# A change to a kernel

A Trainium2 kernel in raw Bass. Each change is traced through the code before it is run; then its result is given, and at the end why.

## The inputs

From the reference program:

~~~python
D_MODEL = 1024
BATCH = 1
SEQ = 128
DEPTH = 2
DEC_BATCH = 1
DEC_SEQ = 256
PAST_LEN = 128
GRID_W = 64
N_MIXERS = 2
N_HYENA_LAYERS = (DEPTH + 1) // 2
N_ATTN_LAYERS = DEPTH // 2
SHORT_CONV = 3
FILTER_HIDDEN = 64
N_BANDS = 16
POS_EMB_DIM = 1 + 2 * N_BANDS
DECAY_TARGET = 1e-2
FAST_DECAY_PCT = 0.3
SLOW_DECAY_PCT = 1.5
N_HEADS = 16
HEAD_DIM = D_MODEL // N_HEADS
WIN_ROWS = 8
WIN_COLS = 16
Q_BLOCK = 128
N_GROUPS = 4
EXPERTS_PER_GROUP = 4
N_EXPERTS = N_GROUPS * EXPERTS_PER_GROUP
TOP_K = 2
D_EXPERT = 512
DEEPNORM_ALPHA = (2 * DEPTH) ** 0.25
DEEPNORM_BETA = (8 * DEPTH) ** -0.25
LN_EPS = 1e-5
kernel_name = 'hybrid_hyena_natten_hmoe_diffusion_step'
~~~

The reference program's inputs, by name, type and shape:

~~~text
x_prompt: float32 [1, 128, 1024]
x_sample: float32 [1, 256, 1024]
cache_k: float32 [1, 1, 16, 128, 64]
cache_v: float32 [1, 1, 16, 128, 64]
c: float32 [1, 1024]
c_ctx: float32 [1024]
w_ada: float32 [2, 1024, 6144]
b_ada: float32 [2, 6144]
ln_g: float32 [2, 2, 1024]
ln_b: float32 [2, 2, 1024]
hy_w_in: float32 [1, 1024, 3072]
hy_b_in: float32 [1, 3072]
hy_conv_w: float32 [1, 3, 3072]
hy_conv_b: float32 [1, 3072]
hy_f_w1: float32 [1, 33, 64]
hy_f_b1: float32 [1, 64]
hy_f_w2: float32 [1, 64, 64]
hy_f_b2: float32 [1, 64]
hy_f_w3: float32 [1, 64, 2048]
hy_f_freq: float32 [1, 64]
hy_decay: float32 [1, 2048]
hy_d: float32 [1, 1024]
hy_w_out: float32 [1, 1024, 1024]
hy_b_out: float32 [1, 1024]
na_w_qkv: float32 [1, 1024, 3072]
na_b_qkv: float32 [1, 3072]
na_rpb: float32 [1, 16, 15, 31]
na_w_out: float32 [1, 1024, 1024]
na_b_out: float32 [1, 1024]
moe_w_group: float32 [2, 1024, 4]
moe_b_group: float32 [2, 4]
moe_w_expert: float32 [2, 1024, 16]
moe_b_expert: float32 [2, 16]
moe_w_up: float32 [2, 16, 1024, 1024]
moe_w_down: float32 [2, 16, 512, 1024]
~~~

## The kernel

This version passes the check below. Parts that the changes do not touch are left out, as marked.

~~~python
import math
from contextlib import ExitStack
import numpy as np
import concourse.bass as bass
from concourse import mybir
D = 1024
KT = D // 128
PROMPT, SAMPLE = 128, 256
TOK = PROMPT + SAMPLE
TT = TOK // 128
COND = [0, 1, 1]
DEPTH = 2
HEADS, DH = 16, 64
PAST = 128
GRID_W, ROWS, WIN_ROWS, WIN_COLS = 64, SAMPLE // 64, 8, 16
RPB_C = 2 * WIN_COLS - 1
RPB_H = (2 * WIN_ROWS - 1) * RPB_C
RPB_WIN = 5 * RPB_C + GRID_W
EXPERTS, GROUPS, PER_GROUP = 16, 4, 4
FE = 512
SLOT_TOK = 32
MAX_NB = TOK // SLOT_TOK
MAX_BLOCKS = 2 * TOK // SLOT_TOK + EXPERTS
FH, FEAT = 64, 33
ALPHA = (2 * DEPTH) ** 0.25
LN_EPS = 1e-5
PAD = TOK + 3
SEQ_AT = [(0, PROMPT, 1), (PROMPT, TOK, PROMPT + 2)]
# ... lines 29 to 42 stand in the diff
                  ("ada0c", 4), ("filt", 12), ("ada0d", 10), ("filtK", 12), ("gm0", 4), ("xm0", 8),
                  *[p for s in range(IN_W) for p in ((f"in_{s}", 4), (f"ada1_{s}", 4))],
                  ("ut", 6), ("dft", 12), ("inv", 8), ("out0", 6), ("gf0", 4), ("xf0", 8),
                  ("logit0", 1), ("rank0", 1), ("tok0", 6), ("gm1", 4), ("xm1", 8), ("qk", 16), ("v", 6), ("kout", 2), ("kctx", 2),
                  ("ot", 8), ("out1", 6), ("gf1", 4), ("xf1", 8), ("logit1", 1), ("rank1", 1), ("tok1", 6)]:
    G_AT[_name] = _at
    _at += _n
ADA_SEG = {0: [("ada0a", 0, 3), ("ada0b", 3, 2), ("ada0c", 5, 2), ("ada0d", 7, 5)],
           1: [(f"ada1_{s}", 2 * s, 2) for s in range(IN_W)]}
def ada_piece(l, n):
    return W_AT[f"ada1_{n // 2}"] + n % 2 if l == 1 else W_AT["ada0"] + n
# ... lines 54 to 61 left out
MC_PREF = MC_THR + MAX_NB
MC_IOTA = MC_PREF + 4
MC_ROW = MC_IOTA + SLOT_TOK
MC_COLS = MC_ROW + 1
def shape_constants():
# ... lines 67 to 73 left out
    cp, sp = tables(PROMPT)
    dft = np.concatenate([tiles(cs), tiles(ss), tiles(cs.T / SAMPLE), tiles(ss.T / SAMPLE),
                          cp, sp, cp.T / PROMPT, sp.T / PROMPT], axis=1).astype(np.float32)
    feats, ts = [], []
    for L in (PROMPT, SAMPLE):
# ... lines 79 to 82 left out
        feats.append(np.concatenate([t, np.cos(ang), -np.sin(ang)], axis=-1))
        ts.append(t[:, 0])
# ... lines 85 to 93 left out
    moe = np.zeros((128, MC_COLS), np.float32)
    moe[:, MC_TRI:MC_TRI + 128] = np.triu(np.ones((128, 128)), 1)
    moe[:, MC_ONES:MC_ONES + 128] = 1.0
    moe[:, MC_BEFORE:MC_BEFORE + 256] = np.tril(np.ones((16, 16)), -1).reshape(-1)
    moe[:, MC_THR:MC_THR + MAX_NB] = np.arange(MAX_NB) * SLOT_TOK
    moe[:, MC_PREF:MC_PREF + 4] = [4, 3, 2, 1]
    moe[:, MC_IOTA:MC_IOTA + SLOT_TOK] = np.arange(SLOT_TOK)
    moe[:, MC_ROW] = np.arange(128) % SLOT_TOK
    return {"k_ident": np.eye(128, dtype=np.float32), "k_dft": dft, "k_feat": feat, "k_cols": cols,
            "k_band": band, "k_moe": moe}
def build(nc, A, y_prompt, y_sample, new_k, new_v):
# ... lines 105 to 109 left out
    with ctx:
        origin = (nc.sbuf_base + 31) // 32 * 32
        def at(name, shape, offset, dt=f32):
            return nc.alloc_sbuf_tensor_at(name, shape, dt, offset=origin + offset)
        RA = RING * 16384
        RX0 = RA + 12288 + 12384
        RTOK = RX0 + 12384
        RK = RTOK + 12288
# ... lines 118 to 123 stand in the diff
        hdif = at("hdif", [128, 3, D], RA + 12288)
        feat = at("feat", [FEAT, TOK], RA)
        marg = at("marg", [FH, TOK], RA + 1536)
        mrnd = at("mrnd", [FH, TOK], RA + 3072)
        mh1 = at("mh1", [FH, TOK], RA + 4608)
        fw1 = at("fw1", [FEAT, FH], RA + 6144)
        fw2 = at("fw2", [FH, FH], RA + 6400)
        Y = at("Y", [128, 3, 2, D], RA)
# ... lines 132 to 140 stand in the diff
        V1 = at("V1", [128, 128], RX0 + 9728)
# ... lines 142 to 148 stand in the diff
        zt = at("zt", [128, 2, PAD + 1], RTOK)
        acc = at("acc", [128, 2, PAD + 1], RTOK + 2 * (PAD + 1) * 4)
        yT = at("yT", [128, KT, TOK], RTOK)
        decay = at("decay", [128, 3, 2 * D], RK)
        K = at("K", [128, 3, 2, D], RK)
        rows = at("rows", [128, 3, D], RK)
        rpb = at("rpb", [128, HEADS, RPB_WIN], RK)
        bm = at("bm", [128, 4, 256], RK + 14336)
        kraw = at("kraw", [128, D], RK + 18432)
        dft = at("dft", [128, DFT_COLS], RM)
        tmp = at("tmp", [128, 2, 512], RM + 10240)
        vctx = at("vctx", [128, D], RM)
        kctxT = at("kctxT", [128, KT, 128], RM + 4096)
        P = at("P", [128, 3, 384], RM + 8192)
        PT = at("PT", [128, 2, 384], RM + 12800)
        bv = at("bv", [128, D], RM + 8192)
        kst = at("kst", [128, D], RK + 20480)
        wr = at("wr", [128, KT, 20], RM)
# ... lines 167 to 178 left out
        R = at("R", [128, 64], RM + 2112)
# ... lines 180 to 182 left out
        NBi = at("NBi", [128, 33], RM + 3936, i32)
# ... lines 184 to 186 left out
        xgT = at("xgT", [128, 2, 4, SLOT_TOK], RM + 5888)
        xgs = at("xgs", [128, 256], RM + 6912)
        sa = at("sa", [128, 128], RM + 7936)
        he = at("he", [128, 128], RM + 8448)
        heT = at("heT", [128, 128], RM + 8960)
        ysb = at("ysb", [128, 256], RM + 9472)
        ohT = at("ohT", [128, TT, 128], RM + 10496)
        hot = at("hot", [128, TT, SLOT_TOK], RM + 12032)
# ... lines 195 to 200 stand in the diff
        gate = at("gate", [128, 2, D], o); o += 8192
        ident = at("ident", [128, 128], o); o += 512
        VT = at("VT", [128, 248], o); o += 992
        mod = [at(f"mod{l}", [128, 48, 2], o + 384 * l) for l in range(2)]; o += 768
        scond = at("scond", [128, KT, 32], o); o += 1024
# ... lines 206 to 211 left out
        sd = at("sd", [128, 3, TT], o); o += 64
        nmax = at("nmax", [128, 48], RK + 14016)
        den = at("den", [128, 48], o); o += 192
        credit = at("credit", [128, 8], o); o += 32
        assert origin + o <= nc.sbuf_usable_end, (origin + o, nc.sbuf_usable_end)
# ... lines 217 to 223 stand in the diff
        first_in, x_in, filt_in, rows_in, moe_in, att_in, dft_in = (
            sem(n) for n in ("first_in", "x_in", "filt_in", "rows_in", "moe_in", "att_in", "dft_in"))
        scond_ready, mod_ready, cond_cols = sem("scond_ready"), sem("mod_ready"), sem("cond_cols")
        cond_sum_ready = sem("cond_sum_ready")
        marg_ready, mh_ready, decay_ready, taps_ready = (
            sem(n) for n in ("marg_ready", "mh_ready", "decay_ready", "taps_ready"))
        dabs_ready, guards_ready, z_ready, z_used, u_ready, Y_ready = (
            sem(n) for n in ("dabs_ready", "guards_ready", "z_ready", "z_used", "u_ready", "Y_ready"))
        var_ready, sd_ready, mean_ready, norm_done, ln_done, dve_step = (
            sem(n) for n in ("var_ready", "sd_ready", "mean_ready", "norm_done", "ln_done", "dve_step"))
        ex_ready, ex_done, M_ready, nb_ready, idx_ready = (
            sem(n) for n in ("ex_ready", "ex_done", "M_ready", "nb_ready", "idx_ready"))
        s_ready, max_ready, p_ready, t_ready, pt_ready, pv_done, o_evac, bm_ready = (
            sem(n) for n in ("s_ready", "max_ready", "p_ready", "t_ready", "pt_ready", "pv_done", "o_evac", "bm_ready"))
        kv_out = sem("kv_out")
        spread_ready, spread_evac, wk_ready, acc_ready, acc_used = (
            sem(n) for n in ("spread_ready", "spread_evac", "wk_ready", "acc_ready", "acc_used"))
        y_out = sem("y_out")
        moe_sems = []
        for l in range(DEPTH):
            moe_sems.append({n: sem(f"{n}{l}") for n in (
                "oh_pair", "oh_moved", "oh_ready", "gathered", "xgs_ready", "xg_turned", "xgT_ready", "up_ready", "sa_ready",
# ... lines 246 to 254 stand in the diff
            eng.wait_ge(evacuated[g % 8], g // 8 + 1)
        def wait_all_evacuated(eng, end):
            for g in range(end - 8, end):
                wait_evacuated(eng, g)
        @block.sync
        def _(sp):
            def last_group(j):
                for l in range(DEPTH):
                    for seg, first, count in ADA_SEG[l]:
                        for n in range(count):
                            if ada_piece(l, first + n) == j:
                                return G_AT[seg] + ada_row(n)
                    if 0 <= j - W_AT[f"out{l}"] < OUT_W:
                        return G_AT[f"out{l}"] + OUT_W * (TT - 1) + j - W_AT[f"out{l}"]
                for s in range(IN_W):
                    if j == W_AT[f"in_{s}"]:
                        return G_AT[f"in_{s}"] + 3
# ... lines 272 to 279 stand in the diff
                    if m <= j < m + MOE_W:
                        sp.wait_ge(expert_done[l], (j - m) // 3 + 1)
                        return
                sp.wait_ge(group_ready, last_group(j) + 1)
# ... lines 284 to 307 stand in the diff
                load(W_AT["ada0"] + s, A["w_ada"][0][:, s * 512:(s + 1) * 512], 8)
            for s in range(IN_W):
                load(W_AT[f"in_{s}"], A["hy_w_in"][0][:, s * 512:(s + 1) * 512], 8)
                for n in range(2 * s, 2 * s + 2):
                    load(ada_piece(1, n), A["w_ada"][1][:, n * 512:(n + 1) * 512], 8)
            for s in range(OUT_W):
                load(W_AT["out0"] + s, A["hy_w_out"][0][:, s * 512:(s + 1) * 512], 8)
            experts(0)
            for s in range(QKV_W):
                load(W_AT["qkv"] + s, A["na_w_qkv"][0][:, s * 512:(s + 1) * 512], 8)
            for s in range(OUT_W):
                load(W_AT["out1"] + s, A["na_w_out"][0][:, s * 512:(s + 1) * 512], 8)
            experts(1)
            for t in range(TT):
                sp.wait_ge(ln_done, 3 * TT + t + 1)
                dst = y_prompt[0] if t == 0 else y_sample[0, (t - 1) * 128:t * 128, :]
                sp.dma_start(dst, x[:, t, :]).then_inc(y_out, 16)
            sp.wait_ge(y_out, 48)
        @block.gpsimd
        def _(pool):
            def row_to_all(dst, src, n):
                return pool.dma_start(dst, bass.AP(src.tensor, src.offset, [[0, 128], [1, n]]))
# ... lines 330 to 335 left out
                pool.dma_start(fcol[:, i:i + 1], A[n].rearrange("a (p o) -> p (a o)", o=1)).then_inc(filt_in, 16)
            row_to_all(dabs[:], A["hy_decay"], 2 * D).then_inc(filt_in, 16)
            pool.dma_start(dft[:], A["k_dft"]).then_inc(dft_in, 16)
            pool.dma_start(band[:], A["k_band"]).then_inc(dft_in, 16)
            pool.dma_start(tmp[0:1, :, :].rearrange("p a n -> p (a n)"), A["hy_d"]).then_inc(dft_in, 16)
            def load_rows(l, which, bias):
                if bias is not None:
                    row_to_all(rows[:, 0, :], bias, D).then_inc(rows_in, 16)
                row_to_all(rows[:, 1, :], A["ln_g"][l, which], D).then_inc(rows_in, 16)
                row_to_all(rows[:, 2, :], A["ln_b"][l, which], D).then_inc(rows_in, 16)
            def moe_side(l):
                S = moe_sems[l]
                pool.wait_ge(ln_done, TT * (2 * l + 1))
                pool.dma_start(wr[:, :, 0:4], A["moe_w_group"][l].rearrange("(k p) n -> p k n", p=128)).then_inc(moe_in, 16)
                pool.dma_start(wr[:, :, 4:20], A["moe_w_expert"][l].rearrange("(k p) n -> p k n", p=128)).then_inc(moe_in, 16)
# ... lines 351 to 359 stand in the diff
            pool.wait_ge(ln_done, TT * 2)
            for i in range(2):
                src = A["na_rpb_rev"]
                first = RPB_H - (WIN_ROWS - 3) * RPB_C - WIN_COLS - (RPB_WIN - 1) + i * RPB_C
                pool.dma_start(rpb[i * GRID_W:(i + 1) * GRID_W, :, :],
                               bass.AP(src.tensor, first, [[1, GRID_W], [RPB_H, HEADS], [1, RPB_WIN]])).then_inc(att_in, 16)
# ... lines 366 to 369 left out
            row_to_all(bv[:], A["na_b_qkv"][:, 2 * D:3 * D], D).then_inc(att_in, 16)
            pool.wait_ge(att_in, 80)
            pool.wait_ge(dft_in, 48)
            for n in range(2 * HEADS):
# ... lines 374 to 377 left out
                nc.gpsimd.tensor_tensor(
                    bm[:, n % 4, :].rearrange("p (r c) -> p r c", c=GRID_W),
                    bass.AP(win.tensor, win.offset, [list(win.ap[0]), [-RPB_C, ROWS], [-1, GRID_W]]),
                    band[:].unsqueeze(1).to_broadcast([128, ROWS, GRID_W]), ALU.add).then_inc(bm_ready, 1)
            pool.wait_ge(o_evac, 6)
            pool.wait_ge(kv_out, 32)
            load_rows(1, 0, A["na_b_out"])
            moe_side(1)
        @block.tensor
        def _(pe):
# ... lines 388 to 391 left out
            def mm(out, lhsT, rhs, first=True, last=True):
                return nc.tensor.matmul(out, lhsT, rhs, start=first, stop=last)
            def ada(l, seg):
                name, first, count = ADA_SEG[l][seg]
                for n in range(count + 1):
                    if n < count:
# ... lines 398 to 404 left out
                        last.then_inc(group_ready, 1)
                    if n >= 1:
# ... lines 407 to 411 left out
                        last.then_inc(group_ready, 1)
            def gates(name, l, first_col):
                for c in range(2):
                    for h in range(2):
# ... lines 416 to 420 left out
                        last.then_inc(group_ready, 1)
            def transpose_tiles(name, src, count):
                for j in range(count):
# ... lines 424 to 426 left out
                    last.then_inc(group_ready, 1)
            def to_tokens(name, src):
                for t in range(TT):
                    for h in range(2):
# ... lines 431 to 433 left out
                        last.then_inc(group_ready, 1)
            pe.wait_ge(first_in, 128)
            out = bank(0)
            nc.tensor.transpose(out[:, 0:128], V1[:], ident[:]).then_inc(group_ready, 1)
            out = bank(1)
            nc.tensor.transpose(out[:, 0:120], V2[0:120, :], ident[0:120, 0:120]).then_inc(group_ready, 1)
# ... lines 440 to 443 left out
            mm(bank(G_AT["mlp0"])[0:FH, 0:TOK], fw1[:], feat[:]).then_inc(group_ready, 1)
            ada(0, 1)
            pe.wait_ge(mh_ready, 1)
            mm(bank(G_AT["mlp1"])[0:FH, 0:TOK], fw2[:], mh1[:]).then_inc(group_ready, 1)
            ada(0, 2)
            pe.wait_ge(mh_ready, 2)
            for t in range(TT):
                for h in range(2):
                    for d in range(2):
                        mm(bank(G_AT["filt"] + 4 * t + 2 * h + d)[:, :], mh2[:, t * 128:(t + 1) * 128],
                           fw3[:, d * D + h * 512:d * D + (h + 1) * 512]).then_inc(group_ready, 1)
# ... lines 455 to 460 left out
            def spectrum(name, cos_src, sin_src):
                for q in range(3):
                    for h in range(2):
                        for r in range(2):
                            out = bank(G_AT[name] + 4 * q + 2 * h + r)
                            src = (cos_src, sin_src)[r]
# ... lines 467 to 473 left out
                            last.then_inc(group_ready, 1)
# ... lines 475 to 482 left out
            for s in range(IN_W):
# ... lines 484 to 486 left out
                for f in range(4):
# ... lines 488 to 490 left out
                    last.then_inc(group_ready, 1)
# ... lines 492 to 497 left out
            for j in range(KT):
# ... lines 499 to 507 left out
                last.then_inc(group_ready, 1)
            wait_all_evacuated(pe, G_AT["out0"])
            def project_out(l, src):
                for t in range(TT):
                    for h in range(OUT_W):
# ... lines 513 to 518 left out
                        last.then_inc(group_ready, 1)
            def moe(l):
                S = moe_sems[l]
                gates(f"gf{l}", l, 40)
                pe.wait_ge(ln_done, TT * (2 * l + 1))
# ... lines 524 to 530 left out
                last.then_inc(group_ready, 1)
# ... lines 532 to 540 left out
                last.then_inc(group_ready, 1)
                to_tokens(f"tok{l}", lambda j, t: hT[:, j, t * 128:(t + 1) * 128])
                wait_all_evacuated(pe, G_AT[f"tok{l}"] + 6)
                first = W_AT[f"moe{l}"]
                def gather():
                    for t in range(TT):
                        for j in range(4):
                            last = mm(ps[1][32 * j:32 * j + 32, 0:256], hot[:, t, :], tok[:, t, 256 * j:256 * j + 256],
                                      t == 0, t == TT - 1)
                    last.then_inc(S["gathered"], 1)
                def turn_gathered():
                    for c in range(2):
                        last = nc.tensor.transpose(ps[1][:, 256 + 128 * c:384 + 128 * c], xgs[:, 128 * c:128 * c + 128], ident[:])
                    last.then_inc(S["xg_turned"], 1)
                def combine(r, end=False):
                    for o in (0, 2, 1, 3):
                        t = (r + o % 2) % TT
                        last = mm(ps[2 + 2 * t + o // 2][:, 256 * (o % 2):256 * (o % 2) + 256],
                                  ohT[32 * o:32 * o + 32, t, :], ysb[32 * o:32 * o + 32, :], False,
                                  end and r == max(t, (t - 1) % TT))
                    return last
                def clear():
                    for b in range(2, 8):
                        mm(ps[b][:, :], ohT[:, 0, :], tok[:, 0, 0:512], True, False)
                pe.wait_ge(S["oh_ready"], 1)
                gather()
                pe.wait_ge(idx_ready, l + 1)
                for k in range(2):
                    for t in range(TT):
                        last = mm(ps[2 + k][:, t * 128:(t + 1) * 128], idxf[:, k, t:t + 1].to_broadcast([128, 128]), ident[:])
                pe.wait_ge(wk_ready, l + 1)
                for k in range(2):
                    for t in range(TT):
                        last = mm(ps[4 + k][:, t * 128:(t + 1) * 128], wk[:, k, t:t + 1].to_broadcast([128, 128]), ident[:])
                last.then_inc(spread_ready, 1)
                pe.wait_ge(S["xgs_ready"], 1)
                turn_gathered()
                pe.wait_ge(S["xgT_ready"], 1)
                pe.wait_ge(S["oh_ready"], 2)
                gather()
                pe.wait_ge(spread_evac, 4 * (l + 1))
                pe.wait_ge(S["ysb_ready"], 1)
# ... lines 583 to 629 stand in the diff
                pe.wait_ge(S["combined"], total * 3 + 1)
                combine(1, True).then_inc(S["combined"], 1)
                pe.wait_ge(S["combined"], total * 3 + 2)
                combine(2, True).then_inc(acc_ready, 1)
                pe.wait_ge(S["xgs_ready"], total + 2)
                pe.wait_ge(acc_used, 6 * (l + 1))
            project_out(0, yT)
            moe(0)
            pe.wait_ge(mod_ready, 2)
            gates("gm1", 1, 16)
            pe.wait_ge(ln_done, TT * 2)
            transpose_tiles("xm1", x, KT)
            wait_all_evacuated(pe, G_AT["qk"])
            for s in range(4):
                i = W_AT["qkv"] + s
                wait_weights(pe, i)
                w = w_view(i, 8, 512)
                for f in range(4):
                    out = bank(G_AT["qk"] + 4 * s + f)
                    for k in range(KT):
                        last = mm(out[:, 0:TOK], w[:, k, f * 128:(f + 1) * 128], hT[:, k, :], k == 0, k == KT - 1)
                    last.then_inc(group_ready, 1)
            for h in range(2):
                i = W_AT["qkv"] + 4 + h
                wait_weights(pe, i)
                w = w_view(i, 8, 512)
                for t in range(TT):
                    out = bank(G_AT["v"] + TT * h + t)
                    for k in range(KT):
                        last = mm(out[:, :], hT[:, k, t * 128:(t + 1) * 128], w[:, k, :], k == 0, k == KT - 1)
                    last.then_inc(group_ready, 1)
            pe.wait_ge(att_in, 80)
            for h in range(2):
                out = bank(G_AT["kout"] + h)
                for j in range(4):
                    last = nc.tensor.transpose(out[:, j * 128:(j + 1) * 128], kraw[:, (4 * h + j) * 128:(4 * h + j + 1) * 128], ident[:])
                last.then_inc(group_ready, 1)
            for h in range(2):
# ... lines 668 to 670 left out
                last.then_inc(group_ready, 1)
# ... lines 672 to 692 left out
            def weigh(u):
                t, h = divmod(u, HEADS)
                half = u // 8
                if u % 8 == 0 and half >= 3:
                    pe.wait_ge(o_evac, half - 2)
# ... lines 698 to 716 left out
            wait_all_evacuated(pe, G_AT["out1"])
# ... lines 718 to 720 left out
        def _(act):
# ... lines 722 to 724 left out
            act.dma_start(V1[112:128, :], A["na_b_qkv"][:, 0:2 * D].rearrange("a (f p) -> (a f) p", p=128)).then_inc(first_in, 16)
            act.dma_start(ident[:], A["k_ident"]).then_inc(first_in, 16)
# ... lines 727 to 734 left out
            def ada(l, seg, from_=0, to=ADA_W + 1):
                name, first, count = ADA_SEG[l][seg]
# ... lines 737 to 800 left out
            def moe(l):
# ... lines 802 to 812 left out
                def gathered(n):
                    act.wait_ge(S["gathered"], n)
                    nc.scalar.activation(xgs[:], ps[1][:, 0:256], ACT.Copy).then_inc(S["xgs_ready"], 1)
# ... lines 816 to 819 left out
                with act.Fori(0, total) as g:
                    act.wait_ge(S["up_ready"], g + 1)
                    nc.scalar.activation(sa[:], ps[0][:, 0:128], ACT.Silu).then_inc(S["sa_ready"], 1)
                    act.wait_ge(S["y_ready"], g + 1)
                    nc.scalar.activation(ysb[:], ps[0][:, 0:256], ACT.Copy).then_inc(S["ysb_ready"], 1)
# ... lines 825 to 830 left out
            for j in range(KT):
                g = G_AT["qk"] + KT + j
                wait_group(act, g)
                nc.scalar.activation(kT[:, j, :], ps[g % 8][:, 0:TOK], ACT.Identity,
                                     bias=VT[:, V_BQK + KT + j:V_BQK + KT + j + 1]).then_inc(evacuated[g % 8], 1)
# ... lines 836 to 874 left out
        def _(dve):
            v = nc.vector
            steps = [0]
            def link(ins):
                steps[0] += 1
                ins.then_inc(dve_step, 1)
                dve.wait_ge(dve_step, steps[0])
# ... lines 882 to 901 left out
            v.scalar_tensor_tensor(out=dabs[:], in0=dabs[:], scalar=-1.0, in1=dabs[:], op0=ALU.mult, op1=ALU.max).then_inc(dabs_ready, 1)
# ... lines 903 to 936 left out
            v.tensor_tensor(hsum[0:1, 1, :], hsum[0:1, 1, :], skip, ALU.add).then_inc(taps_ready, 1)
# ... lines 938 to 957 left out
            for n in range(24):
# ... lines 959 to 962 left out
                W = PAD - 2
# ... lines 964 to 967 left out
                dst = (x0T[:, j, 1:1 + W], uT[:, j, 1:1 + W], a[:, 1:1 + W])[part]
                v.scalar_tensor_tensor(out=dst, in0=z[:, 2:2 + W], scalar=tap[2], in1=a[:, 1:1 + W],
                                       op0=ALU.mult, op1=ALU.add).then_inc(z_used, 1)
                dve.wait_ge(z_used, n + 1)
                if part == 2:
                    ins = v.tensor_tensor(uT[:, j, 1:1 + W], uT[:, j, 1:1 + W], a[:, 1:1 + W], ALU.mult)
                    if j == KT - 1:
# ... lines 975 to 978 left out
            for n in range(6):
# ... lines 980 to 985 left out
                link(v.tensor_tensor(Y[:, q, 0, hs], uc[:, :], K[:, q, 0, hs], ALU.mult))
                v.tensor_tensor(Y[:, q, 1, hs], uc[:, :], K[:, q, 1, hs], ALU.mult).then_inc(evacuated[gc % 8], 1)
                link(v.tensor_tensor(tmp[:, 0, :], us[:, :], K[:, q, 1, hs], ALU.mult))
                v.tensor_tensor(tmp[:, 1, :], us[:, :], K[:, q, 0, hs], ALU.mult).then_inc(evacuated[(gc + 1) % 8], 1)
# ... lines 990 to 992 left out
                v.tensor_tensor(Y[:, q, 1, hs], Y[:, q, 1, hs], tmp[:, 1, :], ALU.add).then_inc(Y_ready, 1)
                dve.wait_ge(Y_ready, n + 1)
            for j in range(KT):
                g = G_AT["inv"] + j
                wait_group(dve, g)
                for a, b, at_ in SEQ_AT:
                    last = v.tensor_tensor(yT[:, j, a:b], ps[g % 8][:, a:b], x0T[:, j, at_:at_ + b - a], ALU.mult)
# ... lines 1000 to 1004 left out
                v.tensor_scalar_add(sd[:, 1, t:t + 1], mv[:, t, 1:2], LN_EPS).then_inc(var_ready, 1)
            def center(n, t):
                dve.wait_ge(sd_ready, TT * n + t + 1)
                link(v.reciprocal(sd[:, 0, t:t + 1], sd[:, 0, t:t + 1]))
                v.tensor_scalar(sd[:, 2, t:t + 1], mv[:, t, 0:1], sd[:, 0, t:t + 1], -1.0, ALU.mult, ALU.mult
                                ).then_inc(mean_ready, 1)
            def affine(n, t):
                dve.wait_ge(norm_done, TT * n + t + 1)
                link(v.tensor_tensor(x[:, t, :], x[:, t, :], rows[:, 1, :], ALU.mult))
                v.tensor_tensor(x[:, t, :], x[:, t, :], rows[:, 2, :], ALU.add).then_inc(ln_done, 1)
            def sum_and_norm(n, add_to_x):
                for t in range(TT):
                    add_to_x(t)
                    statistics(t)
                    if t > 0:
                        affine(n, t - 1)
                    center(n, t)
                affine(n, TT - 1)
                dve.wait_ge(ln_done, TT * (n + 1))
            def residual(l):
                dve.wait_ge(rows_in, 80 * l + 48)
                if l == 0:
                    dve.wait_ge(x_in, 32)
                def add_projection(t):
                    for h in range(OUT_W):
                        g = G_AT[f"out{l}"] + OUT_W * t + h
# ... lines 1031 to 1033 left out
                        v.tensor_tensor(buf, ps[g % 8][:, :], rows[:, 0, hs], ALU.add).then_inc(evacuated[g % 8], 1)
                        wait_evacuated(dve, g)
                        link(v.tensor_tensor(buf, buf, gate[:, COND[t], hs], ALU.mult))
                        link(v.scalar_tensor_tensor(out=x[:, t, hs], in0=x[:, t, hs], scalar=ALPHA, in1=buf,
                                                    op0=ALU.mult, op1=ALU.add))
                sum_and_norm(2 * l, add_projection)
            def first_of(dst, src, top):
                link(v.tensor_tensor(sc4[:], src, top.unsqueeze(2).to_broadcast([128, TT, 4]), ALU.is_equal))
                link(v.tensor_tensor(sc4[:], sc4[:], mc[:, MC_PREF:MC_PREF + 4].unsqueeze(1).to_broadcast([128, TT, 4]), ALU.mult))
                link(v.reduce_max(mx[:, 7, :], sc4[:], AX))
                link(v.tensor_tensor(dst, sc4[:], mx[:, 7, :].unsqueeze(2).to_broadcast([128, TT, 4]), ALU.is_equal))
            def moe(l):
# ... lines 1046 to 1051 left out
                v.tensor_tensor(Lg[:], ps[g % 8][:, 0:60].rearrange("p (t n) -> p t n", t=TT),
                                br[:].unsqueeze(1).to_broadcast([128, TT, 20]), ALU.add).then_inc(evacuated[g % 8], 1)
# ... lines 1054 to 1070 left out
                v.tensor_tensor(Msel[:], M1[:], M2[:], ALU.add).then_inc(M_ready, 1)
# ... lines 1072 to 1090 left out
                v.tensor_copy(NBi[:], nbase[:]).then_inc(nb_ready, 1)
# ... lines 1092 to 1100 left out
                def one_hot(n):
                    dve.wait_ge(S["oh_moved"], n + 1)
                    v.tensor_tensor(oh2[:].rearrange("p k t s -> p (k t) s"),
                                    mc[:, MC_IOTA:MC_IOTA + SLOT_TOK].unsqueeze(1).to_broadcast([128, 2 * TT, SLOT_TOK]),
                                    rel[:].unsqueeze(2).to_broadcast([128, 2 * TT, SLOT_TOK]), ALU.is_equal
# ... lines 1106 to 1110 left out
                    v.tensor_tensor(hot[:], oh2[:, 0, :, :], oh2[:, 1, :, :], ALU.add).then_inc(S["oh_ready"], 1)
                    dve.wait_ge(S["oh_ready"], n + 1)
# ... lines 1113 to 1116 left out
                link(v.tensor_reduce(mx[:, 3, :], ex[:, 0:12].rearrange("p (t g) -> p t g", t=TT), AX, ALU.add))
                link(v.tensor_scalar_add(mx[:, 4, :], ex[:, 12:15], 1.0))
                link(v.tensor_tensor(mx[:, 3, :], mx[:, 3, :], mx[:, 4, :], ALU.mult))
                link(v.reciprocal(wk[:, 0, :], mx[:, 3, :]))
                v.tensor_tensor(wk[:, 1, :], wk[:, 0, :], ex[:, 12:15], ALU.mult).then_inc(wk_ready, 1)
                v.tensor_copy(srow[:], mc[:, MC_ROW:MC_ROW + 1]).then_inc(S["srow_ready"], 1)
                dve.wait_ge(spread_ready, l + 1)
                for k in range(2):
                    v.tensor_copy(pos_all[:, k, :], ps[2 + k][:, 0:TOK]).then_inc(spread_evac, 1)
                    v.tensor_copy(wk_all[:, k, :], ps[4 + k][:, 0:TOK]).then_inc(spread_evac, 1)
                def turned(n):
                    dve.wait_ge(S["xg_turned"], n)
                    v.tensor_copy(xgT[:].rearrange("p c j s -> p (c j s)"), ps[1][:, 256:512]).then_inc(S["xgT_ready"], 1)
# ... lines 1130 to 1132 left out
                total = dve.value_load(NBi[0:1, 32:33], min_val=EXPERTS, max_val=MAX_BLOCKS)
                with dve.Fori(0, total) as g:
                    one_hot(g + 2)
                    dve.wait_ge(S["sa_ready"], g + 1)
                    v.tensor_tensor(he[:], sa[:], ps[0][:, 128:256], ALU.mult).then_inc(S["he_ready"], 1)
                    dve.wait_ge(S["he_turned"], g + 1)
# ... lines 1139 to 1150 stand in the diff
                dve.wait_ge(acc_ready, l + 1)
                def add_experts(t):
                    for h in range(2):
                        hs = slice(h * 512, (h + 1) * 512)
                        v.tensor_tensor(gacc[:, h, :], ps[2 + 2 * t + h][:, :], gate[:, COND[t], hs], ALU.mult
                                        ).then_inc(acc_used, 1)
                    dve.wait_ge(acc_used, 6 * l + 2 * t + 2)
                    link(v.scalar_tensor_tensor(out=x[:, t, :], in0=x[:, t, :], scalar=ALPHA,
                                                in1=gacc[:].rearrange("p h n -> p (h n)"), op0=ALU.mult, op1=ALU.add))
                sum_and_norm(2 * l + 1, add_experts)
            residual(0)
            moe(0)
            gates("gm1")
            modulate_even("xm1", 1, 0, 8)
            for j in range(KT):
                g = G_AT["qk"] + j
                wait_group(dve, g)
                v.tensor_scalar(qT[:, j, :], ps[g % 8][:, 0:TOK], VT[:, V_BQK + j:V_BQK + j + 1], DH ** -0.5,
                                ALU.add, ALU.mult).then_inc(evacuated[g % 8], 1)
            dve.wait_ge(att_in, 80)
            for n in range(6):
# ... lines 1172 to 1175 left out
                v.tensor_tensor(tok[:, t, hs], ps[g % 8][:, :], bv[:, hs], ALU.add).then_inc(evacuated[g % 8], 1)
            units = TT * HEADS
            def maximum(u):
# ... lines 1179 to 1181 left out
                if u >= HEADS:
                    m = u - HEADS
                    dve.wait_ge(bm_ready, m + 1)
                    link(v.tensor_tensor(s[:, 0:256], s[:, 0:256], bm[:, m % 4, :], ALU.add))
# ... lines 1186 to 1201 left out
            for j in range(KT):
                g = G_AT["ot"] + j
                wait_group(dve, g)
                v.tensor_copy(oT[:, j, :], ps[g % 8][:, 0:TOK]).then_inc(evacuated[g % 8], 1)
# ... lines 1206 to 1227 left out
~~~

## The check

Each version is built for the chip and then run in the instruction-level simulator with its race detector on. The run must end, and the outputs must be finite and agree with the reference within bounds. A version can fail by a data race, a semaphore race, a deadlock, NaN or inf, wrong values, a read of memory that it has not written, or a refusal by the build. The simulator fills memory that was never written with NaN and refuses most reads of bytes that still belong to an earlier tile. The race detector takes semaphore waits and drains, with what follows from them, as order. Queue order serves between TensorE's matmuls and transposes, except in the row-tile case below; on another engine it does not order a compute instruction's write after an earlier compute instruction's read, whatever the distance. It also counts as data races, when nothing orders them, two engines on one PSUM bank and 32-partition quadrant, reads included; two matmuls from different row tiles of one tiling mode into one bank and quadrant; and two Pool instructions in which different Q7 cores both read or both write the same 16 partitions, the cores being counted from each operand's start partition. A wait on an engine's compute instruction covers its earlier compute instructions. Most reads of SBUF or PSUM bytes last written under another tensor's name are refused, padding included.

## Change 1, to the kernel above

~~~diff
--- before.py
+++ after.py
@@ -29,14 +29,31 @@
 TILE_AT = [1, PROMPT + 2, PROMPT + 2 + 128]
 NEG = -1.0e30
 RING = 6
+SETS = 3
 ADA_W, IN_W, OUT_W, QKV_W = 12, 6, 2, 6
 MOE_W = 3 * EXPERTS
-W_AT, W_N = {}, {}
-_at = 0
-for _name, _n in [("ada0", ADA_W)] + [p for s in range(IN_W) for p in ((f"in_{s}", 1), (f"ada1_{s}", 2))] + [
-                  ("out0", OUT_W), ("moe0", MOE_W), ("qkv", QKV_W), ("out1", OUT_W), ("moe1", MOE_W)]:
-    W_AT[_name], W_N[_name] = _at, _n
-    _at += _n
+W_AT, W_SLOT, W_COUNT, W_PREV = {}, [], [], []
+def place_weights():
+    turn, last, loads = list(range(RING)), {}, {}
+    at = 0
+    for name, n in ([("ada0", ADA_W)] + [p for s in range(IN_W) for p in ((f"in_{s}", 1), (f"ada1_{s}", 2))]
+                    + [("out0", OUT_W), ("moe0", MOE_W), ("qkv", QKV_W), ("out1", OUT_W), ("moe1", MOE_W)]):
+        W_AT[name] = len(W_SLOT)
+        if name.startswith("moe"):
+            turn = turn[at % RING:] + turn[:at % RING]
+            sets = [turn[0:3], turn[3:6], [RING, RING + 1, RING + 2]]
+            slots = [sets[e % SETS][c] for e in range(EXPERTS) for c in range(3)]
+            turn, at = sets[1] + sets[0], 0
+        else:
+            slots = [turn[(at + s) % RING] for s in range(n)]
+            at += n
+        for slot in slots:
+            loads[slot] = loads.get(slot, 0) + 1
+            W_SLOT.append(slot)
+            W_COUNT.append(loads[slot])
+            W_PREV.append(last.get(slot))
+            last[slot] = len(W_SLOT) - 1
+place_weights()
 G_AT = {}
 _at = 0
 for _name, _n in [("vec", 2), ("ada0a", 6), ("mlp0", 1), ("ada0b", 4), ("mlp1", 1),
@@ -118,6 +135,7 @@
         RM = RK + 24576
         RS = RM + 15872
         ring = [at(f"ring{r}", [128, 4096], r * 16384) for r in range(RING)]
+        ring += [at("ring6", [128, 4096], RA), at("ring7", [128, 4096], RA + 16384), at("ring8", [128, 4096], RK + 8192)]
         hT = at("hT", [128, KT, TOK], RA)
         uT = at("uT", [128, KT, PAD], RA + 12288)
         hsum = at("hsum", [128, 3, D], RA)
@@ -132,9 +150,8 @@
         otok = at("otok", [128, TT, D], RA)
         kT = at("kT", [128, KT, TOK], RA + 12288)
         gacc = at("gacc", [128, 2, 512], RA)
-        pos_all = at("pos_all", [128, 2, TOK], RA + 12288)
-        wk_all = at("wk_all", [128, 2, TOK], RA + 15360)
-        ohk = at("ohk", [128, 2, TOK], RA + 18432)
+        pos_all = at("pos_all", [128, 2, TOK], RK)
+        wk_all = at("wk_all", [128, 2, TOK], RK + 3072)
         x0T = at("x0T", [128, KT, PAD], RX0)
         dabs = at("dabs", [128, 2 * D], RX0)
         mh2 = at("mh2", [FH, TOK], RX0 + 8192)
@@ -142,7 +159,7 @@
         V2 = at("V2", [128, 128], RX0 + 10240)
         qT = at("qT", [128, KT, TOK], RX0)
         oT = at("oT", [128, KT, TOK], RX0)
-        mc = at("mc", [128, MC_COLS], RX0)
+        mc = at("mc", [128, MC_COLS], RX0 + 8192)
         tok = at("tok", [128, TT, D], RTOK)
         fw3 = at("fw3", [FH, 2 * D], RTOK)
         ftmp = at("ftmp", [128, 2, 512], RTOK + 8192)
@@ -195,6 +212,7 @@
         oh2 = at("oh2", [128, 2, TT, SLOT_TOK], RM + 12416)
         rel = at("rel", [128, 2 * TT], RM + 13184)
         srow = at("srow", [128, 1], RM + 13216)
+        ohk = at("ohk", [128, TOK], RM + 13312)
         arow_at = [at("arow0", [128, 2, 512], RS + 12288 + 4096), at("arow1", [128, 2, 512], RTOK + 8192)]
         o = RS
         x = at("x", [128, TT, D], o); o += 12288
@@ -217,7 +235,7 @@
         ps = [ctx.enter_context(nc.psum_tensor(f"bank{i}", [128, 512], f32)) for i in range(8)]
         def sem(name):
             return ctx.enter_context(nc.semaphore(name))
-        w_loaded = [sem(f"w_loaded{r}") for r in range(RING)]
+        w_loaded = [sem(f"w_loaded{r}") for r in range(RING + 3)]
         expert_done = [sem(f"expert_done{l}") for l in range(DEPTH)]
         group_ready = sem("group_ready")
         evacuated = [sem(f"evacuated{b}") for b in range(8)]
@@ -246,9 +264,9 @@
                 "he_ready", "he_turned", "heT_ready", "y_ready", "ysb_ready", "ohk_ready", "ohT_ready", "srow_ready", "combined")})
         block = ctx.enter_context(nc.Block())
         def w_view(i, k, n):
-            return ring[i % RING][:, :].rearrange("p (k n) -> p k n", k=k)
+            return ring[W_SLOT[i]][:, :].rearrange("p (k n) -> p k n", k=k)
         def wait_weights(eng, i):
-            eng.wait_ge(w_loaded[i % RING], 16 * (i // RING + 1))
+            eng.wait_ge(w_loaded[W_SLOT[i]], 16 * W_COUNT[i])
         def wait_group(eng, g):
             eng.wait_ge(group_ready, g + 1)
         def wait_evacuated(eng, g):
@@ -272,8 +290,8 @@
                 s = j - W_AT["qkv"]
                 return G_AT["qk"] + 4 * s + 3 if s < 4 else G_AT["v"] + TT * (s - 4) + TT - 1
             def wait_slot_free(i):
-                j = i - RING
-                if j < 0:
+                j = W_PREV[i]
+                if j is None:
                     return
                 for l in range(DEPTH):
                     m = W_AT[f"moe{l}"]
@@ -284,24 +302,29 @@
             def load(i, src, k):
                 wait_slot_free(i)
                 sp.dma_start(w_view(i, k, 4096 // k), src.rearrange("(k p) n -> p k n", p=128)
-                             ).then_inc(w_loaded[i % RING], 16)
+                             ).then_inc(w_loaded[W_SLOT[i]], 16)
             def experts(l):
                 up, down = A["moe_w_up"][l], A["moe_w_down"][l]
                 first = W_AT[f"moe{l}"]
                 def piece(i, src):
                     sp.dma_start(w_view(i, 4, 1024), src.rearrange("o (k p) n -> p (o k) n", p=128)
-                                 ).then_inc(w_loaded[i % RING], 16)
-                def expert(e, i0, free):
+                                 ).then_inc(w_loaded[W_SLOT[i]], 16)
+                def expert(e, i0):
                     for c in range(3):
-                        free(c)
                         src = (up[bass.ds(e, 1), c * 512:(c + 1) * 512, :] if c < 2 else down[bass.ds(e, 1), :, :])
                         piece(i0 + c, src)
-                for e in range(2):
-                    expert(e, first + 3 * e, lambda c, e=e: wait_slot_free(first + 3 * e + c))
-                with sp.Fori(1, EXPERTS // 2) as p:
-                    for half in range(2):
-                        expert(2 * p + half, first + 3 * half,
-                               lambda c, half=half: sp.wait_ge(expert_done[l], 2 * p + half - 1) if c == 0 else None)
+                for i in range(6):
+                    wait_slot_free(first + i)
+                    src = (up[i // 3:i // 3 + 1, i % 3 * 512:(i % 3 + 1) * 512, :] if i % 3 < 2 else down[i // 3:i // 3 + 1, :, :])
+                    piece(first + i, src)
+                sp.wait_ge(group_ready, G_AT[f"tok{l}"] + 6)
+                expert(2, first + 6)
+                with sp.Fori(1, EXPERTS // SETS) as p:
+                    for n in range(SETS):
+                        sp.wait_ge(expert_done[l], SETS * p + n - 2)
+                        expert(SETS * p + n, first + 3 * n)
+                sp.wait_ge(expert_done[l], EXPERTS - SETS)
+                expert(EXPERTS - 1, first)
             for s in range(ADA_W):
                 if s == 1:
                     sp.wait_ge(first_in, 128)
@@ -351,9 +374,10 @@
                 row_to_all(br[:, 0:4], A["moe_b_group"][l], 4).then_inc(moe_in, 16)
                 row_to_all(br[:, 4:20], A["moe_b_expert"][l], 16).then_inc(moe_in, 16)
                 pool.dma_start(mc[:], A["k_moe"]).then_inc(moe_in, 16)
-                load_rows(l, 1, None)
                 nc.gpsimd.memset(ysb[:], 0.0).then_inc(S["ysb_ready"], 1)
                 nc.gpsimd.memset(ohT[:], 0.0).then_inc(S["ohT_ready"], 1)
+                pool.wait_ge(expert_done[l], EXPERTS - 1)
+                load_rows(l, 1, None)
             pool.wait_ge(Y_ready, 6)
             load_rows(0, 0, A["hy_b_out"])
             moe_side(0)
@@ -583,47 +607,50 @@
                 pe.wait_ge(S["ohT_ready"], 1)
                 clear()
                 pe.wait_ge(nb_ready, l + 1)
-                with pe.Fori(0, EXPERTS // 2) as p:
-                    for half in range(2):
-                        i0 = first + 3 * half
-                        nb = pe.value_load(NBi[0:1, bass.ds(2 * p + half, 1)], min_val=1, max_val=MAX_NB)
-                        base = pe.value_load(NBi[0:1, bass.ds(2 * p + half + 16, 1)], min_val=0, max_val=MAX_BLOCKS)
-                        pe.wait_ge(S["ysb_ready"], base + 1)
-                        for c in range(3):
-                            pe.wait_ge(w_loaded[(i0 + c) % RING], 16 * p + 16 * ((i0 + c) // RING + 1))
-                            mm(ps[0][0:2, 0:2], ident[:, 0:2], ident[:, 0:2])
-                        wup = [w_view(i0 + c, 4, 1024) for c in range(2)]
-                        wd = w_view(i0 + 2, 4, 1024)
-                        with pe.Fori(0, nb) as b:
-                            w1 = base + b + 1
-                            pe.wait_ge(S["ysb_ready"], w1)
-                            for k in range(KT):
-                                w = wup[k // 4][:, k % 4, :].rearrange("p (g q n) -> p q g n", g=2, q=4)
-                                for q in range(4):
-                                    last = mm(ps[0][32 * q:32 * q + 32, 0:256].rearrange("s (g n) -> s g n", g=2),
-                                              xgT[:, k % 2, k // 2, :], w[:, q, :, :], k == 0, k == KT - 1)
-                            last.then_inc(S["up_ready"], 1)
-                            pe.wait_ge(S["ohT_ready"], w1)
-                            combine(0).then_inc(S["combined"], 1)
-                            pe.wait_ge(S["xgs_ready"], w1 + 1)
-                            turn_gathered()
-                            pe.wait_ge(S["combined"], w1 * 3 - 2)
-                            combine(1).then_inc(S["combined"], 1)
-                            pe.wait_ge(S["he_ready"], w1)
-                            nc.tensor.transpose(ps[0][:, 256:384], he[:], ident[:]).then_inc(S["he_turned"], 1)
-                            pe.wait_ge(S["combined"], w1 * 3 - 1)
-                            combine(2).then_inc(S["combined"], 1)
-                            pe.wait_ge(S["heT_ready"], w1)
+                def expert(e, n, p):
+                    i0 = first + 3 * n
+                    nb = pe.value_load(NBi[0:1, bass.ds(e, 1)], min_val=1, max_val=MAX_NB)
+                    base = pe.value_load(NBi[0:1, bass.ds(e + 16, 1)], min_val=0, max_val=MAX_BLOCKS)
+                    pe.wait_ge(S["ysb_ready"], base + 1)
+                    for c in range(3):
+                        pe.wait_ge(w_loaded[W_SLOT[i0 + c]], 16 * p + 16 * W_COUNT[i0 + c])
+                        mm(ps[0][0:2, 0:2], ident[:, 0:2], ident[:, 0:2])
+                    wup = [w_view(i0 + c, 4, 1024) for c in range(2)]
+                    wd = w_view(i0 + 2, 4, 1024)
+                    with pe.Fori(0, nb) as b:
+                        w1 = base + b + 1
+                        pe.wait_ge(S["ysb_ready"], w1)
+                        for k in range(KT):
+                            w = wup[k // 4][:, k % 4, :].rearrange("p (g q n) -> p q g n", g=2, q=4)
                             for q in range(4):
-                                for o in range(4):
-                                    last = mm(ps[0][32 * o:32 * o + 32, 0:256], heT[:, 32 * q:32 * q + 32],
-                                              wd[:, q, 256 * o:256 * o + 256], q == 0, q == 3)
-                            last.then_inc(S["y_ready"], 1)
-                            pe.wait_ge(S["xgT_ready"], w1 + 1)
-                            pe.wait_ge(S["oh_ready"], w1 + 2)
-                            gather()
-                        pe.wait_ge(S["ysb_ready"], base + nb + 1)
-                        mm(ps[0][0:2, 0:2], ident[:, 0:2], ident[:, 0:2]).then_inc(expert_done[l], 1)
+                                last = mm(ps[0][32 * q:32 * q + 32, 0:256].rearrange("s (g n) -> s g n", g=2),
+                                          xgT[:, k % 2, k // 2, :], w[:, q, :, :], k == 0, k == KT - 1)
+                        last.then_inc(S["up_ready"], 1)
+                        pe.wait_ge(S["ohT_ready"], w1)
+                        combine(0).then_inc(S["combined"], 1)
+                        pe.wait_ge(S["xgs_ready"], w1 + 1)
+                        turn_gathered()
+                        pe.wait_ge(S["combined"], w1 * 3 - 2)
+                        combine(1).then_inc(S["combined"], 1)
+                        pe.wait_ge(S["he_ready"], w1)
+                        nc.tensor.transpose(ps[0][:, 256:384], he[:], ident[:]).then_inc(S["he_turned"], 1)
+                        pe.wait_ge(S["combined"], w1 * 3 - 1)
+                        combine(2).then_inc(S["combined"], 1)
+                        pe.wait_ge(S["heT_ready"], w1)
+                        for q in range(4):
+                            for o in range(4):
+                                last = mm(ps[0][32 * o:32 * o + 32, 0:256], heT[:, 32 * q:32 * q + 32],
+                                          wd[:, q, 256 * o:256 * o + 256], q == 0, q == 3)
+                        last.then_inc(S["y_ready"], 1)
+                        pe.wait_ge(S["xgT_ready"], w1 + 1)
+                        pe.wait_ge(S["oh_ready"], w1 + 2)
+                        gather()
+                    pe.wait_ge(S["ysb_ready"], base + nb + 1)
+                    mm(ps[0][0:2, 0:2], ident[:, 0:2], ident[:, 0:2]).then_inc(expert_done[l], 1)
+                with pe.Fori(0, EXPERTS // SETS) as p:
+                    for n in range(SETS):
+                        expert(SETS * p + n, n, p)
+                expert(EXPERTS - 1, 0, EXPERTS // SETS)
                 total = pe.value_load(NBi[0:1, 32:33], min_val=EXPERTS, max_val=MAX_BLOCKS)
                 pe.wait_ge(S["ohT_ready"], total + 1)
                 combine(0, True).then_inc(S["combined"], 1)
@@ -1139,12 +1166,13 @@
                     v.tensor_copy(heT[:], ps[0][:, 256:384]).then_inc(S["heT_ready"], 1)
                     turned(g + 2)
                     dve.wait_ge(S["srow_ready"], g + 1)
-                    for k in range(2):
-                        v.scalar_tensor_tensor(out=ohk[:, k, :], in0=pos_all[:, k, :], scalar=srow[:], in1=wk_all[:, k, :],
-                                               op0=ALU.is_equal, op1=ALU.mult).then_inc(S["ohk_ready"], 1)
+                    v.scalar_tensor_tensor(out=ohk[:], in0=pos_all[:, 0, :], scalar=srow[:], in1=wk_all[:, 0, :],
+                                           op0=ALU.is_equal, op1=ALU.mult).then_inc(S["ohk_ready"], 1)
+                    dve.wait_ge(S["combined"], g * 3 + 3)
+                    v.scalar_tensor_tensor(out=ohT[:].rearrange("p t n -> p (t n)"), in0=pos_all[:, 1, :], scalar=srow[:],
+                                           in1=wk_all[:, 1, :], op0=ALU.is_equal, op1=ALU.mult).then_inc(S["ohk_ready"], 1)
                     dve.wait_ge(S["ohk_ready"], g * 2 + 2)
-                    dve.wait_ge(S["combined"], g * 3 + 3)
-                    v.tensor_tensor(ohT[:].rearrange("p t n -> p (t n)"), ohk[:, 0, :], ohk[:, 1, :], ALU.add
+                    v.tensor_tensor(ohT[:].rearrange("p t n -> p (t n)"), ohT[:].rearrange("p t n -> p (t n)"), ohk[:], ALU.add
                                     ).then_inc(S["ohT_ready"], 1)
                     v.tensor_scalar_add(srow[:], srow[:], float(SLOT_TOK)).then_inc(S["srow_ready"], 1)
                 dve.wait_ge(rows_in, 80 * (l + 1))
~~~

### Trace

1. The hunks, in order.
 - Placement: `W_SLOT`, `W_COUNT` and `W_PREV` replace `i % RING`; `SETS = 3`.
 - `ring6` at RA, `ring7` at RA+16384, `ring8` at RK+8192, 16384 bytes each.
 - `pos_all` and `wk_all` move to RK and RK+3072. `ohk` leaves RA+18432.
 - `mc` moves to RX0+8192.
 - `ohk` becomes one [128, TOK] tile at RM+13312.
 - `w_loaded` grows to 9 semaphores.
 - `w_view`, `wait_weights`, `wait_slot_free` and `load` use the tables.
 - The SP expert loop runs in threes, with a tail.
 - Pool issues `load_rows(l, 1, None)` after `expert_done[l]` reaches 15.
 - The PE expert body becomes a function run in threes plus a tail.
 - DVE writes the second one-hot product straight into `ohT`, then adds `ohk`.

2. Slots. Before moe0, `at` is 12 + 18 + 2 = 32, and 32 % 6 = 2, so `turn` = [2,3,4,5,0,1]. The sets are [2,3,4], [5,0,1], [6,7,8]. Expert 15 uses set 0. Then `turn` = [5,0,1,2,3,4], qkv takes those, and out1 takes 5,0. At moe1 `at` = 8, so the sets are [1,2,3], [4,5,0], [6,7,8].
 PE waits for `16 * p + 16 * W_COUNT[i0 + c]`. For p=0 that is the set's first load in this layer, p=4 the fifth, and the tail with p=5 and n=0 the sixth of set 0. In layer 1, set 2 starts at count 6, after five loads in layer 0. The counts agree.

3. SP loop. `expert(2, first + 6)` uses set 2. In the `Fori`, p=1, n=0 waits for 1 (expert 0 done) and loads expert 3 over set 0. p=2, n=1 waits for 5 (expert 4 done) and loads 7 over set 1. p=4, n=2 waits for 12 (expert 11 done) and loads 14 over set 2. The tail waits for 13 (expert 12 done) and loads 15 over set 0. PE increments `expert_done` once per expert, so no cycle arises. For qkv, slot 5 has predecessor expert 13, and the wait is `(j - m) // 3 + 1` = 14. That closes.

4. Could `ring6` or `ring7` overwrite live data? `ring6` covers `hT`. SP waits `group_ready >= G_AT[tok] + 6`, after every `to_tokens` transpose reading `hT`. `ring7` ends at RX0 + 8096, since RX0 = RA + 24672. `mc` begins at RX0+8192; its 561 counted columns end near RX0+10436, inside the 12384-byte region. Old readers of `uT`, `x0T`, `kT`, `qT` and `oT` precede the residual's `ln_done`, which PE awaits before the router. `gacc` at RA is written after `acc_ready`, when the experts are finished. Closed.

5. `ring8` spans RK+8192 to RK+24576, over part of `decay` and `K`, `rows[:, 2]`, part of `rpb`, `nmax`, `bm`, `kraw` and `kst`. Are the residual's rows still read when expert 2 is loaded? The last affine op reads `rows[:, 2, :]` and itself increments `ln_done`; PE waits for it before the tok groups, and SP waits for those. The later `rpb` load waits `ln_done` 6, after moe0. In layer 1, `kv_out` is awaited by Pool before `load_rows(1, 0, ...)`, which the residual needs. Closed.

6. `ohk` at RM+13312 takes 1536 bytes and ends at RM+14848, below RS = RM+15872. The printed neighbour `srow` ends at RM+13220. `PT` overlaps it, but is attention data dead by then. Is `ohk` rewritten in trip g+1 before trip g's add has read it? The add is followed by the `srow` increment, and trip g+1 waits `srow_ready >= g + 2`, which covers the earlier add. Closed.

7. `ohT` is now written twice by DVE. The first write follows `dve.wait_ge(S["combined"], g * 3 + 3)`, so all three combine steps of that trip have read it. The wait on `ohk_ready` at `g * 2 + 2` covers both products before the in-place add. At g=0 the Pool memset is ordered through PE's `ohT_ready` wait and `combined`. The read is by tensor `ohT` under its own name. Closed.

8. `rows` and the new `wk_all`. `rows` is [128, 3, 1024] fp32 at RK, so `rows[:, 1, :]` is RK+4096 to RK+8192 and `rows[:, 2, :]` is RK+8192 to RK+12288. `wk_all` is [128, 2, 384] fp32 at RK+3072: half 0 is RK+3072..4608, half 1 is RK+4608..6144. Thus `rows[:, 1, :]` overlays the last 512 bytes of half 0 and all of half 1. `pos_all` ends at RK+3072 and is clear.
 Writer: `pool.wait_ge(expert_done[l], EXPERTS - 1)` then `load_rows(l, 1, None)`, whose first DMA is `row_to_all(rows[:, 1, :], ...)`. Reader: each DVE trip has `in1=wk_all[:, 0, :]` and `in1=wk_all[:, 1, :]`.

9. Are all those reads over at `expert_done` 15? That value means experts 0 to 14 are done. Expert 15 has at least one block: `nb` has `min_val=1`, and `total` counts all blocks. Before those reads its DVE trip waits `sa_ready` at g+1, which needs `up_ready` from expert 15's up matmuls. PE issues those after the matmul that raised `expert_done` to 15, in program order. So in trip total−1 the reads of `wk_all` necessarily come after the value that releases Pool.
 The trip's waits are `oh_moved`, `oh_pair`, `gathered`, `oh_ready`, `sa_ready`, `he_turned`, `xg_turned`, `srow_ready`, `combined` and `ohk_ready`. None is fed by the row load. DVE's `rows_in` wait stands after the loop, and Pool awaits nothing from expert 15. The DMA write and the DVE reads are therefore unordered on every schedule, in layer 0 already. The wait of 15 fits `ring8`, whose last user is expert 14, but not `wk_all`.

10. What shows first? The Trainium skill (DMA page) puts a DMA's fixed cost near 2 µs, so bytes may land before, during or after the last trips' reads. If they land before, the read meets bytes written as `rows`, or ln_g values enter `ohT`. The conflict itself is a data race whichever way it falls.

11. The rest: PE's body is moved, with the same waits. The dummy matmuls still precede the weight use. DVE's `rows_in >= 80 * (l + 1)` is still met, as Pool's later load needs only expert 14. No deadlock is seen.

12. Ranking: the unordered DMA into `rows[:, 1, :]` over `wk_all` is certain on every schedule, first in layer 0's last expert. A refused stale read is the less likely first symptom. The forecast is a data race.

Verdict before the run: it fails with a data race (chance of passing: 4 in 100).

### Result

The version failed with a data race.

~~~text
RaceCondition: Single-core race (core 0)
WRITE(rows_90) without proper synchronization with prior op READ(wk_all_73) which is DVE instruction #624, but this WRITE is only synchronized with DVE instructions through #623. The current op is SDMA packets on SWDGE queue 0 (qPoolDynamic) engines 0,1,2,3,4,5,6,7,8,9,10,11,12,13,14,15 (#20 on engine 0).
Prior Instruction I-5472 : DVE TensorScalarPtr wait:S[srow_ready0]>=R[DVE_tmp_5463] out=[dt.float32@ohk_134_set:[[384, 128], [1, 384]]] in=[dt.float32@pos_all_72_set:[[768, 128], [1, 384]], dt.float32@srow_133_set:[[1, 128], [1, 1]], dt.float32@wk_all_73_set:[[768, 128], [1, 384]]] op0=AluOpType.is_equal reverse0=False op1=AluOpType.mult reverse1=False apply_transpose=False is_tensor_scalar_addr=False is_scalar_tensor_tensor=True is_tensor_tensor_scan=False negate_second_output=False  update:S[ohk_ready0]++1
Current Instruction I-448 :  PL DMACopy wait:S[expert_done0]>=15 out=[dt.float32@rows_90_set+1024:[[3072, 128], [1, 1024]]] in=[dt.float32@in_ln_g_set+1024:[[0, 128], [1, 1024]]] queue=qPoolDynamic mode=Copy oob_is_err=True cce_op=AluOpType.bypass single_packet=False ant_dge_precooked=False  update:S[rows_in]+=16
~~~

## Trying a fix

Steps 8 and 9 found this: I-448 writes `rows[:, 1, :]` (offset +1024) after only `expert_done0` >= 15, while DVE #624, I-5472, still reads `wk_all`. Pool must wait until the last trip ends; `acc_ready` follows PE's wait for `ohT_ready` at `total + 1`.

~~~diff
--- before.py
+++ after.py
@@ -377,5 +377,5 @@
                 nc.gpsimd.memset(ysb[:], 0.0).then_inc(S["ysb_ready"], 1)
                 nc.gpsimd.memset(ohT[:], 0.0).then_inc(S["ohT_ready"], 1)
-                pool.wait_ge(expert_done[l], EXPERTS - 1)
+                pool.wait_ge(acc_ready, l + 1)
                 load_rows(l, 1, None)
             pool.wait_ge(Y_ready, 6)
~~~

The final combines follow the last `ohT` sum, which follows both reads of `wk_all`; PE order also covers expert 14's reads of `ring8`. The new risk is a deadlock: DVE waits for `rows_in`, but only after its trips, and PE needs nothing later from DVE before raising `acc_ready`. Row counts stay 32 and 48 bytes-independent increments. The left risk is a hidden overlap fault in the moved tiles. Chance of passing: 84 in 100.

The patched version passed the check.

The run confirms that `acc_ready` at `l + 1` comes late enough and causes no deadlock; the patched version was not run on a chip. It cures the fault and keeps the three sets. It gives up the overlap of the row load with expert 15 and the closing combines. `rows[:, 2, :]` touches `ring8` but not `wk_all`, so it did not need the later wait.

## Why change 1 failed

The rule is the check's: a DMA write needs a wait, or what follows from one, that covers earlier reads of its bytes by DVE. The latest DVE work that `expert_done` at 15 covers is what PE's `xgT_ready` wait at `w1 + 1` covers, hence not the products behind `turned` in that trip. Before the change `wk_all` lay at RA+15360, apart from `rows`. A chip could be harmed: ln_g bytes can become combine weights in expert 15's trips (not run).

The trace in hindsight. The right cause was reached. Step 8 found the overlap and step 9 the missing order. Step 12 places the fault "first in layer 0's last expert"; the first unordered read is one trip earlier, the `ohk` product of expert 14's last block, immediately after the `turned` copy that PE's `xgT_ready` wait covers. That agrees with #623 and #624. The other numbers recount: 5 loads of set 2 in layer 0, `ring7` ending at RX0+8096, `mc` near RX0+10436, `ohk` ending at RM+14848. Steps 4 to 7 are supported by the patched version passing with those lines unchanged. Step 4's column count rests partly on left-out offsets.

To carry over. When a buffer moves onto a region that a later DMA refills, check that the DMA's wait covers the last read and write of the overlapped bytes in every tile: here the expert counter covered the weight slot but not the DVE reads of `wk_all`.
